# Two-layer decoder trunk: SGU and causal-attention mixers, DeepNorm, gated embeddings

A Trainium2 kernel in Tile, and a series of changes to it. Each change is traced through the code, then its result is given.

The kernel runs two layers over 256 tokens and 2048 features, mostly with features on the partitions and tokens along the free dimension. The operands of the large matmuls are split into a float32r part and its remainder, and three of the four cross products are summed, either per 128-feature column (`column_units`) or per token block (`row_unit`). `load_weights` brings weight chunks by DMA into `wr` tiles and splits them into three `wh`/`wl` slots, ahead of the matmuls that `weights` serves in chunk order. `after` adds the projected mixer output to the residual rows in `R`, normalises them with statistics taken by matmuls into `st` and `rb`, and adds a sigmoid gate times a projected embedding. Tile derives the waits from tile accesses and hands out 18 `t2`, 21 `t4` and 8 `bank` slots, while `tick` issues deferred work between matmul units.

## The reference

~~~python
import jax, jax.numpy as jnp
from jax import lax
import numpy as np
D_MODEL = 2048
BATCH = 1
SEQ = 256
DEPTH = 2
N_MIXERS = 2
N_A_LAYERS = (DEPTH + 1) // 2
N_B_LAYERS = DEPTH // 2
BRANCH_WIDTH = D_MODEL
SGU_CHUNK = 128
SGU_GROUPS = 16
SGU_GROUP_WIDTH = BRANCH_WIDTH // SGU_GROUPS
MOBA_HEADS = 16
MOBA_HEAD_DIM = BRANCH_WIDTH // MOBA_HEADS
MOBA_BLOCK = 256
MOBA_TOP_K = 3
MOBA_Q_CHUNK = 16
PLE_DIM = 256
LN_EPS = 1e-5
DEEPNORM_ALPHA = (2 * DEPTH) ** 0.25
DEEPNORM_BETA = (8 * DEPTH) ** -0.25
kernel_name = "hybrid_sgu_moba_deepnorm_ple"
def layer_norm(x, g, b):
    xf = x.astype(jnp.float32)
    mu = jnp.mean(xf, axis=-1, keepdims=True)
    var = jnp.mean(jnp.square(xf - mu), axis=-1, keepdims=True)
    y = (xf - mu) * lax.rsqrt(var + LN_EPS)
    return (y * g.astype(jnp.float32) + b.astype(jnp.float32)).astype(x.dtype)
def sgu_mixer(x, w_in, v_g, v_b, w_s, b_s):
    B, S, _ = x.shape
    W = BRANCH_WIDTH
    h = x @ w_in
    uv = jax.nn.gelu(h[..., :2 * W])
    z = h[..., 2 * W:]
    u, v = uv[..., :W], uv[..., W:]
    v = layer_norm(v, v_g, v_b)
    nc = S // SGU_CHUNK
    v = v.reshape(B, nc, SGU_CHUNK, SGU_GROUPS, SGU_GROUP_WIDTH)
    causal = jnp.tril(jnp.ones((SGU_CHUNK, SGU_CHUNK), dtype=bool))
    w_causal = jnp.where(causal[None], w_s, jnp.zeros_like(w_s))
    s = jnp.einsum('gts,bnsgc->bntgc', w_causal, v) + b_s.T[None, None, :, :, None]
    s = s.reshape(B, S, W)
    return u * s * jax.nn.silu(z)
def moba_mixer(x, w_in):
    B, S, _ = x.shape
    H, hd, BLK, QC = MOBA_HEADS, MOBA_HEAD_DIM, MOBA_BLOCK, MOBA_Q_CHUNK
    h = x @ w_in
    q, k, v, z = jnp.split(h, 4, axis=-1)
    def heads(t):
        return t.reshape(B, S, H, hd).transpose(0, 2, 1, 3)
    q = heads(q) * (hd ** -0.5)
    k, v = heads(k), heads(v)
    nb = -(-S // BLK)
    pad = ((0, 0), (0, 0), (0, nb * BLK - S), (0, 0))
    k_blocks = jnp.pad(k, pad).reshape(B, H, nb, BLK, hd)
    v_blocks = jnp.pad(v, pad).reshape(B, H, nb, BLK, hd)
    k_mean = jnp.mean(k_blocks, axis=3)
    n_sel = min(MOBA_TOP_K, nb)
    blk_ids = jnp.arange(nb)
    b_ix = jnp.arange(B)[:, None, None, None]
    h_ix = jnp.arange(H)[None, :, None, None]
    neg_inf = jnp.float32(-jnp.inf)
    def chunk(c):
        q0 = c * QC
        qc = lax.dynamic_slice_in_dim(q, q0, QC, axis=2)
        own = q0 // BLK
        gate = jnp.einsum('bhqd,bhnd->bhqn', qc, k_mean).astype(jnp.float32)
        gate = jnp.where((blk_ids < own)[None, None, None, :], gate, neg_inf)
        _, idx = lax.top_k(gate, n_sel)
        slot_valid = jnp.repeat(jnp.arange(n_sel) < own, BLK)
        k_sel = k_blocks[b_ix, h_ix, idx].reshape(B, H, QC, n_sel * BLK, hd)
        v_sel = v_blocks[b_ix, h_ix, idx].reshape(B, H, QC, n_sel * BLK, hd)
        s_sel = jnp.einsum('bhqd,bhqkd->bhqk', qc, k_sel).astype(jnp.float32)
        s_sel = jnp.where(slot_valid[None, None, None, :], s_sel, neg_inf)
        k_own = lax.dynamic_slice_in_dim(k_blocks, own, 1, axis=2)[:, :, 0]
        v_own = lax.dynamic_slice_in_dim(v_blocks, own, 1, axis=2)[:, :, 0]
        s_own = jnp.einsum('bhqd,bhkd->bhqk', qc, k_own).astype(jnp.float32)
        q_pos = q0 + jnp.arange(QC)
        k_pos = own * BLK + jnp.arange(BLK)
        s_own = jnp.where((k_pos[None, :] <= q_pos[:, None])[None, None], s_own, neg_inf)
        probs = jax.nn.softmax(jnp.concatenate([s_sel, s_own], axis=-1), axis=-1).astype(v.dtype)
        o = jnp.einsum('bhqk,bhqkd->bhqd', probs[..., :n_sel * BLK], v_sel)
        o = o + jnp.einsum('bhqk,bhkd->bhqd', probs[..., n_sel * BLK:], v_own)
        return o
    out = lax.map(chunk, jnp.arange(S // QC))
    out = out.transpose(1, 0, 3, 2, 4).reshape(B, S, H * hd)
    return out * jax.nn.silu(z)
def setup_inputs(seed: int = 0) -> dict:
    key = jax.random.key(seed)
    ks = jax.random.split(key, 14)
    D, W = D_MODEL, BRANCH_WIDTH
    f32 = jnp.float32
    x = jax.random.normal(ks[0], (BATCH, SEQ, D), f32)
    p = jax.random.normal(ks[1], (DEPTH, BATCH, SEQ, PLE_DIM), f32)
    w_in_a = jax.random.normal(ks[2], (N_A_LAYERS, D, 3 * W), f32) * D ** -0.5
    sgu_norm_g = 1.0 + 0.05 * jax.random.normal(ks[3], (N_A_LAYERS, W), f32)
    sgu_norm_b = 0.05 * jax.random.normal(ks[4], (N_A_LAYERS, W), f32)
    w_s = jax.random.normal(ks[5], (N_A_LAYERS, SGU_GROUPS, SGU_CHUNK, SGU_CHUNK), f32) * SGU_CHUNK ** -0.5
    b_s = 1.0 + 0.1 * jax.random.normal(ks[6], (N_A_LAYERS, SGU_GROUPS, SGU_CHUNK), f32)
    w_in_b = jax.random.normal(ks[7], (N_B_LAYERS, D, 4 * W), f32) * D ** -0.5
    w_out = jax.random.normal(ks[8], (DEPTH, W, D), f32) * (W ** -0.5 * DEEPNORM_BETA)
    ln_g = 1.0 + 0.05 * jax.random.normal(ks[9], (DEPTH, D), f32)
    ln_b = 0.05 * jax.random.normal(ks[10], (DEPTH, D), f32)
    w_ple_gate = jax.random.normal(ks[11], (DEPTH, D, D), f32) * D ** -0.5
    w_ple_proj = jax.random.normal(ks[12], (DEPTH, PLE_DIM, D), f32) * PLE_DIM ** -0.5
    return {"x": x, "p": p, "w_in_a": w_in_a, "sgu_norm_g": sgu_norm_g,
            "sgu_norm_b": sgu_norm_b, "w_s": w_s, "b_s": b_s, "w_in_b": w_in_b,
            "w_out": w_out, "ln_g": ln_g, "ln_b": ln_b,
            "w_ple_gate": w_ple_gate, "w_ple_proj": w_ple_proj}
def reference(x, p, w_in_a, sgu_norm_g, sgu_norm_b, w_s, b_s, w_in_b,
              w_out, ln_g, ln_b, w_ple_gate, w_ple_proj):
    for i in range(DEPTH):
        j = i // N_MIXERS
        if i % N_MIXERS == 0:
            y = sgu_mixer(x, w_in_a[j], sgu_norm_g[j], sgu_norm_b[j], w_s[j], b_s[j])
        else:
            y = moba_mixer(x, w_in_b[j])
        y = y @ w_out[i]
        x = layer_norm(DEEPNORM_ALPHA * x + y, ln_g[i], ln_b[i])
        x = x + jax.nn.sigmoid(x @ w_ple_gate[i]) * (p[i] @ w_ple_proj[i])
    return x
_drawn_inputs = setup_inputs
def setup_inputs(seed=0):
    import zlib
    import numpy as np
    out = dict(_drawn_inputs(seed))
    spreads = {}
    factors = {'sgu_norm_g': 23.188, 'sgu_norm_b': 22.864, 'b_s': 5.06}
    for name, (base, spread) in spreads.items():
        noise = np.random.default_rng([zlib.crc32(name.encode()), seed]).standard_normal(out[name].shape)
        drawn = base * np.exp(spread * noise) if base else spread * noise
        out[name] = __import__('jax').numpy.asarray(drawn.astype(out[name].dtype))
    for name, factor in factors.items():
        out[name] = (out[name] * factor).astype(out[name].dtype)
    return out
~~~

## The kernel

This version passes the check below.

~~~python
from contextlib import ExitStack
import concourse.bass as bass
import concourse.tile as tile
from concourse import mybir
from concourse._compat import with_exitstack
from concourse.masks import make_identity
F32 = mybir.dt.float32
F32R = mybir.dt.float32r
AF = mybir.ActivationFunctionType
ALU = mybir.AluOpType
P = 128
D = 2048
S = 256
KT = D // P
NM = S // P
NS = D // 512
PLE = 256
DEPTH = 2
EPS = 1e-5
ALPHA = (2 * DEPTH) ** 0.25
HD = 128
QK_SCALE = HD ** -0.5
MASKED = -3.0e38
AHEAD = 2
WARM = 8
PP_AHEAD = (1, 2)
PP_MID = 2
ON_POOL = (2, 4, 6)
PARTS = 2
NT4 = 21
NT2 = 18
def f32(ap):
    return ap.bitcast(F32)
@with_exitstack
def decoder_trunk(ctx: ExitStack, tc: tile.TileContext, xT, pT, wv_a, wu_a, wz_a, w_sT, b_s,
                  wv_b, wqkz_b, w_out, w_gate, w_proj, cols, out):
    nc = tc.nc
    consts = ctx.enter_context(tc.tile_pool(name="consts", bufs=1))
    wpool = ctx.enter_context(tc.tile_pool(name="wpool", bufs=3))
    act = ctx.enter_context(tc.tile_pool(name="act", bufs=1))
    small = ctx.enter_context(tc.tile_pool(name="small", bufs=4))
    psum = ctx.enter_context(tc.tile_pool(name="psum", bufs=8, space=bass.MemoryType.PSUM))
    def t2(name):
        return act.tile([P, 512], F32, name=name, tag="t2", bufs=NT2)
    def t4(name):
        return act.tile([P, 1024], F32R, name=name, tag="t4", bufs=NT4)
    def bank(name):
        return psum.tile([P, 512], F32, name=name, tag="bank", bufs=8)
    def in2(t):
        return t.rearrange("p (i s) -> p i s", i=2)
    def split(src, n="s", g=2):
        t = t4(n).rearrange("p (g h s) -> p g h s", g=g, h=2)
        src = src.rearrange("p (g s) -> p g s", g=g)
        nc.scalar.activation(t[:, :, 0, :], src, AF.Copy)
        nc.vector.tensor_sub(t[:, :, 1, :], src, f32(t[:, :, 0, :]))
        return t
    def of_two(t):
        return [t[:, i] for i in range(2)]
    chunks = [wv_a[k] for k in range(KT)] + [wu_a[f] for f in range(KT)] + [wz_a[f] for f in range(KT)]
    for i in range(DEPTH):
        if i == 1:
            chunks += [wv_b[h, c] for h in range(2) for c in range(KT // 2)]
            chunks += [wqkz_b[j * KT + h] for h in range(KT) for j in range(2)]
            chunks += [wqkz_b[2 * KT + f] for f in range(KT)]
        chunks += [w_out[i, f] for f in range(KT)]
        chunks += [w_proj[i, h] for h in range(2)]
        chunks += [w_gate[i, f] for f in range(KT)]
    ready = []
    taken = [0]
    def load_weights():
        src = chunks[len(ready)]
        hi = wpool.tile([P, D], F32R, name="wh", tag="wh")
        lo = wpool.tile([P, D], F32R, name="wl", tag="wl")
        parts = 4 if len(ready) < 3 else PARTS
        n = D // parts
        for i in range(parts):
            c = slice(i * n, (i + 1) * n)
            raw = wpool.tile([P, D // PARTS], F32, name="wr", tag="wr", bufs=4)[:, 0:n]
            nc.sync.dma_start(raw, src[:, c])
            nc.scalar.activation(hi[:, c], raw, AF.Copy)
            nc.vector.tensor_sub(lo[:, c], raw, f32(hi[:, c]))
        ready.append((hi, lo))
    def weights(ahead=AHEAD):
        while len(ready) < min(taken[0] + 1 + ahead, len(chunks)):
            load_weights()
        taken[0] += 1
        hl, ready[taken[0] - 1] = ready[taken[0] - 1], None
        return hl
    ident = consts.tile([P, P], F32, name="ident")
    make_identity(nc, ident)
    ones = consts.tile([P, P], F32R, name="ones")
    nc.gpsimd.memset(f32(ones), 1.0)
    avg = consts.tile([P, P], F32R, name="avg")
    nc.gpsimd.memset(f32(avg), 1.0 / D)
    half = consts.tile([P, NM], F32, name="half")
    nc.gpsimd.memset(half, -0.5)
    col = consts.tile([P, 6, KT], F32, name="col")
    nc.gpsimd.dma_start(col, cols)
    causal = consts.tile([P, 3, P], F32, name="causal")
    nc.gpsimd.memset(causal, 0.0)
    for b in (0, 2):
        nc.gpsimd.affine_select(out=causal[:, b, :], in_=causal[:, b, :], pattern=[[-1, P]],
                                compare_op=ALU.is_ge, fill=MASKED, base=0, channel_multiplier=1)
    later = []
    def at(units, f, *args):
        later.append([units, f, args])
    def tick():
        due = [t for t in later if t[0] <= 1]
        later[:] = [[n - 1, f, a] for n, f, a in later if n > 1]
        for _, f, a in due:
            f(*a)
    def column_units(n, xs, step=KT, joined=False):
        ps = [bank("f") for _ in range(n)]
        ws_ = []
        for k0 in range(0, KT, step):
            for u in range(n):
                if k0 == 0:
                    ws_.append([t.rearrange("p (k c) -> p k c", k=KT) for t in weights()])
                wh, wl = ws_[u]
                for k in range(k0, k0 + step):
                    lh = (ps[u][:, 0:S], wl[:, k, :], xs[k][:, 0, :])
                    if joined:
                        ms = [(ps[u][:, 0:S], wh[:, k, :], xs[k][:, h, :]) for h in range(2)] + [lh]
                    else:
                        ms = [(ps[u], wh[:, k, :], xs[k].rearrange("p h s -> p (h s)"))]
                        ms.insert(k < KT - 1, lh)
                    for j, m in enumerate(ms):
                        nc.tensor.matmul(*m, start=k == 0 and j == 0,
                                         stop=k == KT - 1 and j == len(ms) - 1, skip_group_check=True)
                if k0 + step == KT:
                    tick()
        return ps
    def halves_sum(o, ps):
        nc.scalar.activation(o, ps[:, 0:S], AF.Copy)
        nc.vector.tensor_add(o, o, ps[:, S:2 * S])
    def row_unit(banks, ks, xs, order=None):
        NN = len(banks[0])
        wh, wl = (t.rearrange("p (k n c) -> p k n c", k=len(ks), n=NN) for t in weights())
        def three(i, m, ns):
            k = ks[i]
            c = slice(m * P, (m + 1) * P)
            xh, xl = xs[k][:, 0, c], xs[k][:, 1, c]
            for n in ns:
                nc.tensor.matmul(banks[m][n], xh, wh[:, i, n, :], start=k == 0, stop=False)
                nc.tensor.matmul(banks[m][n], xh, wl[:, i, n, :], start=False, stop=False)
            for n in ns:
                nc.tensor.matmul(banks[m][n], xl, wh[:, i, n, :], start=False, stop=k == KT - 1)
        if order:
            for m, n in order:
                for i in range(len(ks)):
                    three(i, m, [n])
        else:
            for i in range(len(ks)):
                for m in range(NM):
                    three(i, m, range(NN))
        tick()
    warm = bank("warm")
    for _ in range(WARM):
        nc.tensor.matmul(warm[:, 0:P], ident, ident, start=True, stop=True)
    xs = [None] * KT
    def load_x(k):
        raw = t2("xr")
        nc.sync.dma_start(in2(raw), xT[:, k:k + 2, :])
        xs[k:k + 2] = of_two(split(raw, "x"))
    ws, bs, q4 = [None] * 4, [None] * 4, [None] * 4
    def load_mixing(j):
        raw = t2("wsr")
        c = slice(j * 512, (j + 1) * 512)
        nc.sync.dma_start(raw, w_sT[:, c])
        nc.gpsimd.affine_select(out=raw, in_=raw, pattern=[[0, 4], [1, P]], compare_op=ALU.is_ge,
                                fill=0.0, base=0, channel_multiplier=-1)
        ws[j] = split(raw, "ws", 4)
        bs[j] = t2("bs")
        nc.sync.dma_start(bs[j], b_s[c].partition_broadcast(P))
    def mixing_bias(j):
        rp = bank("rs")
        rp4 = rp.rearrange("p (g t) -> p g t", g=4)
        nc.tensor.matmul(rp4, ones, ws[j][:, :, 0, :], start=True, stop=False)
        nc.tensor.matmul(rp4, ones, ws[j][:, :, 1, :], start=False, stop=True)
        q4[j] = t2("q4")
        for i in range(4):
            c = slice(i * P, (i + 1) * P)
            nc.vector.scalar_tensor_tensor(q4[j][:, c], rp[:, c], col[:, 1, 4 * j + i:4 * j + i + 1],
                                           bs[j][:, c], op0=ALU.mult, op1=ALU.add)
    load_x(0)
    for j in range(4):
        at(5 + 2 * j, load_mixing, j)
    vb = [[bank("v") for _ in range(NS)] for _ in range(NM)]
    for k in range(KT):
        row_unit(vb, (k,), xs, [(m, n) for m in range(NM) for n in range(NS)] if k == KT - 1 else None)
        if k % 2 == 0 and k + 2 < KT:
            load_x(k + 2)
    v = [[None] * NS for _ in range(NM)]
    vst = small.tile([P, NM, NS, 6], F32, name="vst")
    vmv = small.tile([P, NM, 2], F32, name="vmv")
    vs = [[None] * NS for _ in range(NM)]
    for m in range(NM):
        for n in range(NS):
            v[m][n] = t2("v")
            nc.scalar.activation(v[m][n], vb[m][n], AF.Gelu_apprx_tanh)
            nc.vector.bn_stats(vst[:, m, n, :], v[m][n])
        nc.vector.bn_aggr(vmv[:, m, :], vst[:, m])
    vrs = small.tile([P, NM], F32, name="vrs")
    nc.vector.tensor_scalar(vrs, vmv[:, :, 1], EPS, None, op0=ALU.add)
    nc.gpsimd.tensor_tensor(vrs, vrs, half, op=ALU.pow)
    def norm_v(n):
        for m in range(NM):
            nc.vector.tensor_scalar(v[m][n], v[m][n], vmv[:, m, 0:1], vrs[:, m:m + 1],
                                    op0=ALU.subtract, op1=ALU.mult)
            vs[m][n] = split(v[m][n], "vn", 1)[:, 0]
    us = [None] * (KT // 2)
    def spatial(f):
        s = t2("s")
        for i in range(2):
            g = 2 * f + i
            sp = bank("sp").rearrange("p (m h t) -> p m h t", m=NM, h=2)
            w = ws[g // 4][:, g % 4]
            for m in range(NM):
                vh, vl = (vs[m][g // 4][:, j, (g % 4) * P:(g % 4 + 1) * P] for j in range(2))
                nc.tensor.matmul(sp[:, m], vh, w, start=True, stop=False, skip_group_check=True)
                nc.tensor.matmul(sp[:, m, 0, :], vl, w[:, 0, :], start=False, stop=True,
                                 skip_group_check=True)
            q = q4[g // 4][:, (g % 4) * P:(g % 4 + 1) * P]
            o = s[:, i * S:(i + 1) * S].rearrange("p (m t) -> p m t", m=NM)
            nc.vector.scalar_tensor_tensor(o, sp[:, :, 0, :], col[:, 0, g:g + 1],
                                           q[:, None, :].to_broadcast([P, NM, P]), op0=ALU.mult, op1=ALU.add)
            nc.vector.scalar_tensor_tensor(o, sp[:, :, 1, :], col[:, 0, g:g + 1], o,
                                           op0=ALU.mult, op1=ALU.add)
        nc.vector.tensor_mul(us[f], us[f], s)
    def feature_pairs(emit, xs, first=1, n=KT // 2):
        for j in range(n):
            t = t2("fp")
            ps = []
            if j == 0 and first > 1:
                ps = column_units(2, xs, first)
            for i in range(2):
                b = ps[i] if ps else column_units(1, xs)[0]
                halves_sum(t[:, i * S:(i + 1) * S], b)
            emit(j, t)
    for n in range(NS):
        at(2 * n + 1, norm_v, n)
        at(2 * n + 2, mixing_bias, n)
    for f in range(KT // 2):
        at(2 * f + 5, spatial, f)
    def gelu_u(j, t):
        nc.scalar.activation(t, t, AF.Gelu_apprx_tanh)
        us[j] = t
    feature_pairs(gelu_u, xs)
    def gated(o):
        br = []
        def emit(j, t):
            nc.scalar.activation(t, t, AF.Silu)
            nc.vector.tensor_mul(t, t, o[j])
            br.extend(of_two(split(t, "b")))
        feature_pairs(emit, xs)
        return br
    br = gated(us)
    def after(i, br, R):
        ps_ = t2("pr")
        nc.sync.dma_start(in2(ps_), pT[i])
        pk = of_two(split(ps_, "p"))
        acc = t2("acc")
        sd, sq = acc[:, 0:S], acc[:, S:2 * S]
        def rows(f):
            return R[f // 2][:, (f % 2) * S:(f % 2 + 1) * S]
        acc0 = t2("acc0")
        c0 = acc0[:, 0:S]
        shift = acc0[:, S:2 * S]
        H = KT // 2
        def square(f, q):
            nc.scalar.activation(q, rows(f), AF.Square)
        def gather(f):
            if f == 0:
                square(f, sq)
                nc.vector.tensor_copy(sd, rows(0))
            else:
                q = t2("q")[:, 0:S]
                square(f, q)
                nc.vector.tensor_add(sd, sd, rows(f))
                nc.vector.tensor_add(sq, sq, q)
        first = column_units(2, br, 8)
        for f in range(H):
            ps = first[f] if f < 2 else column_units(1, br)[0]
            r = rows(f)
            nc.vector.scalar_tensor_tensor(r, r, ALPHA, ps[:, 0:S], op0=ALU.mult, op1=ALU.add)
            nc.vector.tensor_add(r, r, ps[:, S:2 * S])
            if f == 1:
                nc.vector.tensor_add(c0, rows(0), rows(1))
            elif f:
                nc.vector.tensor_add(c0, c0, rows(f))
        ch = t4("ch")
        nc.scalar.activation(ch[:, 0:S], c0, AF.Copy)
        nc.vector.tensor_sub(ch[:, S:2 * S], c0, f32(ch[:, 0:S]))
        for f in range(H, KT):
            last = f == KT - 1
            ps = column_units(1, br, joined=last)[0]
            if f == H:
                cb = bank("cb")
                nc.tensor.matmul(cb[:, 0:S], avg, ch[:, 0:S], start=True, stop=False)
                nc.tensor.matmul(cb[:, 0:S], avg, ch[:, S:2 * S], start=False, stop=True)
                nc.scalar.activation(shift, cb[:, 0:S], AF.Copy, scale=2.0)
            r = rows(f)
            if f == H:
                nc.vector.scalar_tensor_tensor(r, r, ALPHA, shift, op0=ALU.mult, op1=ALU.subtract)
            nc.vector.tensor_add(r, r, ps[:, 0:S])
            if not last:
                nc.vector.tensor_add(r, r, ps[:, S:2 * S])
                n = rows(f + 1)
                nc.vector.scalar_tensor_tensor(n, n, ALPHA, shift, op0=ALU.mult, op1=ALU.subtract)
                for o in ([f - H, f] if f < KT - 2 else [f - H, H - 1, f]):
                    if o < H:
                        nc.vector.tensor_sub(rows(o), rows(o), shift)
                    gather(o)
        q = t2("q")[:, 0:S]
        square(KT - 1, q)
        st, rb = bank("st"), bank("rb")
        for j, (d_, q_) in enumerate(((sd, sq), (rows(KT - 1), q))):
            for u, src in enumerate((d_, q_)):
                for m in range(NM):
                    nc.tensor.matmul(st[:, 2 * m + u:2 * m + u + 1], src[:, m * P:(m + 1) * P], f32(avg[:, 0:1]),
                                     start=j + u + m == 0, stop=j == 1, skip_group_check=True)
            nc.tensor.matmul(rb[:, 0:S], f32(avg), d_, start=j == 0, stop=j == 1)
        mu = t2("mu")[:, 0:S]
        nc.scalar.activation(mu, rb[:, 0:S], AF.Copy)
        st2 = st[:, 0:2 * NM].rearrange("p (m u) -> p m u", u=2)
        rv = small.tile([P, NM], F32, name="rv")
        nc.scalar.activation(rv, st2[:, :, 0], AF.Square)
        nc.vector.scalar_tensor_tensor(rv, st2[:, :, 1], EPS, rv, op0=ALU.add, op1=ALU.subtract)
        nc.gpsimd.tensor_tensor(rv, rv, half, op=ALU.pow)
        diag = t2("diag")[:, 0:S]
        for m in range(NM):
            nc.vector.tensor_scalar(diag[:, m * P:(m + 1) * P], ident, rv[:, m:m + 1], None, op0=ALU.mult)
        pp = []
        wp = []
        def embed(j):
            if j % 4 == 0:
                wp[:] = [t.rearrange("p (k c) -> p k c", k=2) for t in weights(PP_AHEAD[j // 4])]
            wh, wl = wp
            ps = bank("pp")
            for u in range(2):
                o = ps[:, u * S:(u + 1) * S]
                c = slice(((2 * j + u) % 8) * P, ((2 * j + u) % 8 + 1) * P)
                for k in range(2):
                    nc.tensor.matmul(o, wh[:, k, c], pk[k][:, 0, :], start=k == 0, stop=False)
                    nc.tensor.matmul(o, wh[:, k, c], pk[k][:, 1, :], start=False, stop=False)
                    nc.tensor.matmul(o, wl[:, k, c], pk[k][:, 0, :], start=False, stop=k == 1)
            pp.append(t2("pp"))
            nc.scalar.activation(pp[j], ps, AF.Copy)
        for j in range(PP_MID):
            embed(j)
        nc.tensor.matmul(rb[:, S:2 * S], f32(ones), diag, start=True, stop=True, skip_group_check=True)
        rstd = rb[:, S:2 * S]
        gcol, bcol = col[:, 2 + 2 * i], col[:, 3 + 2 * i]
        xn = []
        def norm_pair(j):
            r2 = in2(R[j])
            (nc.gpsimd if j in ON_POOL else nc.vector).tensor_sub(r2, r2, mu[:, None, :].to_broadcast([P, 2, S]))
            t = t4("xn").rearrange("p (g h s) -> p g h s", g=2, h=2)
            for u in range(2):
                k = 2 * j + u
                g, b = gcol[:, k:k + 1], bcol[:, k:k + 1]
                nc.vector.scalar_tensor_tensor(r2[:, u, :], r2[:, u, :], g, rstd, op0=ALU.mult, op1=ALU.mult)
                nc.scalar.activation(t[:, u, 0, :], r2[:, u, :], AF.Identity, bias=b)
                nc.vector.scalar_tensor_tensor(t[:, u, 1, :], r2[:, u, :], b, f32(t[:, u, 0, :]),
                                               op0=ALU.add, op1=ALU.subtract)
            xn.extend(of_two(t))
        for j in range(KT // 2):
            norm_pair(j)
            if PP_MID + j < KT // 2:
                embed(PP_MID + j)
        xo = []
        def emit(j, t):
            nc.scalar.activation(t, t, AF.Sigmoid)
            nc.vector.tensor_mul(t, t, pp[j])
            for u in range(2):
                finish(2 * j + u, t[:, u * S:(u + 1) * S])
            if i < DEPTH - 1:
                xo.extend(of_two(split(R[j], "x2")))
        def finish(f, t):
            r = rows(f)
            nc.vector.scalar_tensor_tensor(r, r, bcol[:, f:f + 1], t, op0=ALU.add, op1=ALU.add)
            if i == DEPTH - 1:
                nc.sync.dma_start(out[f * P:(f + 1) * P, :], r)
        if i < DEPTH - 1:
            feature_pairs(emit, xn, 4)
            return xo
        feature_pairs(emit, xn, 4, KT // 2 - 1)
        for f in (KT - 2, KT - 1):
            ps = column_units(1, xn, joined=True)[0][:, 0:S]
            t = t2("sg")[:, 0:S]
            nc.scalar.activation(t, ps, AF.Sigmoid)
            nc.vector.tensor_mul(t, t, pp[f // 2][:, (f % 2) * S:(f % 2 + 1) * S])
            finish(f, t)
    x0 = [t2("x0") for _ in range(KT // 2)]
    for j in range(KT // 2):
        nc.sync.dma_start(in2(x0[j]), xT[:, 2 * j:2 * j + 2, :])
    xs = after(0, br, x0)
    vk = [[None] * NS for _ in range(NM)]
    order = [(m, n) for m in range(NM) for n in range(2)]
    for h in range(2):
        banks = [[bank("y") for _ in range(2)] for _ in range(NM)]
        for c in range(KT // 2):
            row_unit(banks, (2 * c, 2 * c + 1), xs, order if c == KT // 2 - 1 else None)
        for m, n in order:
            vk[m][2 * h + n] = split(banks[m][n], "vk", 1)[:, 0]
    oT = [None] * (KT // 2)
    blocks = (slice(0, P), slice(P, 3 * P))
    w3 = slice(0, 3 * P)
    def scores(h, qk):
        qh, ql = qk[:, 0, 0, :], qk[:, 0, 1, :]
        kh, kl = qk[:, 1, 0, :], qk[:, 1, 1, :]
        c0, c1 = slice(0, P), slice(P, S)
        sc = bank("sc")
        o = sc.rearrange("p (a b) -> p a b", b=P)[:, 0:4:3, :]
        nc.tensor.matmul(o, qh[:, c0], qk[:, 1, :, c0], start=True, stop=False, skip_group_check=True)
        nc.tensor.matmul(sc[:, c0], ql[:, c0], kh[:, c0], start=False, stop=True, skip_group_check=True)
        o = sc[:, blocks[1]]
        nc.tensor.matmul(o, qh[:, c1], kh, start=True, stop=False, skip_group_check=True)
        nc.tensor.matmul(o, qh[:, c1], kl, start=False, stop=False, skip_group_check=True)
        nc.tensor.matmul(o, ql[:, c1], kh, start=False, stop=True, skip_group_check=True)
        s = t2("sm")
        nc.vector.tensor_add(s[:, w3], sc[:, w3], causal.rearrange("p a b -> p (a b)"))
        nc.vector.tensor_add(s[:, c0], s[:, c0], sc[:, 3 * P:4 * P])
        mx = small.tile([P, NM], F32, name="mx")
        sm = small.tile([P, NM], F32, name="sum")
        for m in range(NM):
            nc.vector.tensor_reduce(mx[:, m:m + 1], s[:, blocks[m]], axis=mybir.AxisListType.X, op=ALU.max)
        nc.vector.tensor_scalar(mx, mx, -QK_SCALE, None, op0=ALU.mult)
        for m in range(NM):
            nc.scalar.activation(s[:, blocks[m]], s[:, blocks[m]], AF.Exp, scale=QK_SCALE,
                                 bias=mx[:, m:m + 1], accum_out=sm[:, m:m + 1])
        nc.vector.reciprocal(sm, sm)
        for m in range(NM):
            nc.vector.tensor_scalar(s[:, blocks[m]], s[:, blocks[m]], sm[:, m:m + 1], None, op0=ALU.mult)
        at(2, probs, h, s)
    def probs(h, s):
        tp = bank("pt")
        for b in range(3):
            nc.tensor.transpose(tp[:, b * P:(b + 1) * P], s[:, b * P:(b + 1) * P], ident)
        p = t4("pb").rearrange("p (h s) -> p h s", h=2)
        nc.scalar.activation(p[:, 0, w3], tp[:, w3], AF.Copy)
        nc.vector.tensor_sub(p[:, 1, w3], tp[:, w3], f32(p[:, 0, w3]))
        at(1, values, h, p)
    def values(h, p):
        ov = bank("ov")
        hc = slice((h % 4) * HD, (h % 4 + 1) * HD)
        c0, c1 = slice(0, S), slice(2 * P, 3 * P)
        steps = ((0, c0, 0, p[:, 0, c0]), (0, c0, 0, p[:, 1, c0]), (0, c0, 1, p[:, 0, c0]),
                 (1, slice(P, 3 * P), 0, p[:, :, c1]), (1, slice(P, S), 1, p[:, 0, c1]))
        for j, (m, n, a, b) in enumerate(steps):
            nc.tensor.matmul(ov[:, n], vk[m][h // 4][:, a, hc], b, start=j == 0, stop=j == 4,
                             skip_group_check=True)
        if h % 2 == 0:
            oT[h // 2] = t2("o")
        o = oT[h // 2][:, (h % 2) * S:(h % 2 + 1) * S]
        nc.scalar.activation(o, ov[:, 0:S], AF.Copy)
        nc.vector.tensor_add(o[:, P:S], o[:, P:S], ov[:, S:3 * P])
    def head(h, t):
        at(1, scores, h, split(t, "qk"))
    for h in range(KT):
        t = t2("qk")
        for j in range(2):
            halves_sum(t[:, j * S:(j + 1) * S], column_units(1, xs)[0])
        head(h, t)
    br = gated(oT)
    after(1, br, x0)
def kernel(x, p, w_in_a, sgu_norm_g, sgu_norm_b, w_s, b_s, w_in_b, w_out, ln_g, ln_b,
           w_ple_gate, w_ple_proj):
    import numpy as np
    import concourse.bacc as bacc
    from concourse.bass_utils import run_bass_kernel_spmd
    def lay(a):
        return np.ascontiguousarray(np.asarray(a))
    def by_column(w):
        w = np.asarray(w)
        return lay(w.reshape(w.shape[0] // P, P, w.shape[1] // P, P).transpose(2, 1, 0, 3)).reshape(
            w.shape[1] // P, P, -1)
    def by_half(w):
        w = np.asarray(w)
        return lay(w.reshape(w.shape[0] // (2 * P), 2, P, 2, D // 2).transpose(3, 0, 2, 1, 4)).reshape(
            2, w.shape[0] // (2 * P), P, D)
    x, p, w_in_a, w_in_b = (np.asarray(a) for a in (x, p, w_in_a, w_in_b))
    wa, wb = w_in_a[0], w_in_b[0]
    def tiles_of(a):
        a = np.asarray(a)
        return a.reshape(-1, KT, P).transpose(2, 0, 1)
    ln_g, ln_b = np.asarray(ln_g), np.asarray(ln_b)
    vecs = np.stack([np.asarray(sgu_norm_g)[0], np.asarray(sgu_norm_b)[0], ln_g[0], ln_b[0], ln_g[1], ln_b[1]])
    arrays = {
        "xT": lay(x[0].T.reshape(KT, P, S).transpose(1, 0, 2)),
        "pT": lay(p[:, 0].transpose(0, 2, 1).reshape(DEPTH, PLE // P, P, S).transpose(0, 2, 1, 3)),
        "wv_a": lay(wa[:, D:2 * D].reshape(KT, P, D)),
        "wu_a": by_column(wa[:, :D]),
        "wz_a": by_column(wa[:, 2 * D:]),
        "w_sT": lay(np.asarray(w_s)[0].transpose(2, 0, 1).reshape(P, KT * P)),
        "b_s": lay(np.asarray(b_s)[0].reshape(-1)),
        "wv_b": by_half(wb[:, 2 * D:3 * D]),
        "wqkz_b": by_column(np.concatenate([wb[:, :2 * D], wb[:, 3 * D:]], axis=1)),
        "w_out": np.stack([by_column(w) for w in np.asarray(w_out)]),
        "w_gate": np.stack([by_column(w) for w in np.asarray(w_ple_gate)]),
        "w_proj": np.stack([by_half(w)[:, 0] for w in np.asarray(w_ple_proj)]),
        "cols": lay(tiles_of(vecs)),
    }
    nc = bacc.Bacc("TRN2", target_bir_lowering=False, num_devices=1)
    args = [nc.dram_tensor(f"in_{k}", a.shape, mybir.dt.from_np(a.dtype), kind="ExternalInput").ap()
            for k, a in arrays.items()]
    o = nc.dram_tensor("out", (D, S), F32, kind="ExternalOutput").ap()
    with tile.TileContext(nc) as tc:
        decoder_trunk(tc, *args, o)
    r = run_bass_kernel_spmd(nc, [{f"in_{k}": a for k, a in arrays.items()}], core_ids=[0])
    return lay(r.results[0]["out"].T).reshape(1, S, D)
~~~

## The check

Each version is built for the chip and then run in the instruction-level simulator with its race detector on. The run must end, and the outputs must be finite and agree with the reference within bounds. A version can fail by a data race (a PSUM bank conflict among them), a semaphore race, a deadlock, NaN or inf, wrong values, a read of memory that it has not written, or a refusal by the build. The simulator fills memory that was never written with NaN and refuses most reads of bytes that still belong to an earlier tile. Tile gives a tile its slot at its first write; tiles of one tag take their slots in the order in which the code first writes them, while other ready work may be reordered; a deadlock over slots is found when the kernel is built.

## Change 1, to the kernel above

~~~diff
--- before.py
+++ after.py
@@ -318,7 +318,7 @@
             for u, src in enumerate((d_, q_)):
                 for m in range(NM):
                     nc.tensor.matmul(st[:, 2 * m + u:2 * m + u + 1], src[:, m * P:(m + 1) * P], f32(avg[:, 0:1]),
-                                     start=j + u + m == 0, stop=j == 1, skip_group_check=True)
+                                     start=j == 0, stop=j == 1, skip_group_check=True)
             nc.tensor.matmul(rb[:, 0:S], f32(avg), d_, start=j == 0, stop=j == 1)
         mu = t2("mu")[:, 0:S]
         nc.scalar.activation(mu, rb[:, 0:S], AF.Copy)
@@ -445,16 +445,20 @@
         ov = bank("ov")
         hc = slice((h % 4) * HD, (h % 4 + 1) * HD)
         c0, c1 = slice(0, S), slice(2 * P, 3 * P)
-        steps = ((0, c0, 0, p[:, 0, c0]), (0, c0, 0, p[:, 1, c0]), (0, c0, 1, p[:, 0, c0]),
-                 (1, slice(P, 3 * P), 0, p[:, :, c1]), (1, slice(P, S), 1, p[:, 0, c1]))
-        for j, (m, n, a, b) in enumerate(steps):
-            nc.tensor.matmul(ov[:, n], vk[m][h // 4][:, a, hc], b, start=j == 0, stop=j == 4,
-                             skip_group_check=True)
+        vh, vl = (vk[0][h // 4][:, j, hc] for j in range(2))
+        nc.tensor.matmul(ov[:, 0:S], vh, p[:, 0, c0], start=True, stop=False, skip_group_check=True)
+        nc.tensor.matmul(ov[:, 0:S], vh, p[:, 1, c0], start=False, stop=False, skip_group_check=True)
+        nc.tensor.matmul(ov[:, 0:S], vl, p[:, 0, c0], start=False, stop=True, skip_group_check=True)
+        vh, vl = (vk[1][h // 4][:, j, hc] for j in range(2))
+        nc.tensor.matmul(ov[:, S:2 * S].rearrange("p (h s) -> p h s", h=2), vh, p[:, :, c1],
+                         start=True, stop=False, skip_group_check=True)
+        nc.tensor.matmul(ov[:, S:S + P], vl, p[:, 0, c1], start=False, stop=True, skip_group_check=True)
         if h % 2 == 0:
             oT[h // 2] = t2("o")
         o = oT[h // 2][:, (h % 2) * S:(h % 2 + 1) * S]
         nc.scalar.activation(o, ov[:, 0:S], AF.Copy)
-        nc.vector.tensor_add(o[:, P:S], o[:, P:S], ov[:, S:3 * P])
+        for a in (2, 3):
+            nc.vector.tensor_add(o[:, P:S], o[:, P:S], ov[:, a * P:(a + 1) * P])
     def head(h, t):
         at(1, scores, h, split(t, "qk"))
     for h in range(KT):
~~~

The change starts every `j == 0` matmul into `st` with `start=True`, and in `values` gives the second key block its own group in `ov[:, S:2 * S]`, summed by two adds. Two things are to be checked: whether every column of `st` sums its `j == 0` and `j == 1` products, and whether `ov[:, 0:S]` keeps its finished sum when the second group starts.

The four `j == 0` matmuls write columns 0, 2, 1 and 3 of the one bank `st`, in that order, each on 128 partitions and now each with `start=True`. The PSUM page of the Trainium skill says that such a matmul clears the written bits of its whole 2 KiB bank on the quadrants it writes, and not the data. After column 3 only that column's bit is set. In pass `j == 1`, columns 0, 2 and 1 find clear bits and are overwritten with the products of `rows(KT - 1)` or, in column 1, of its square. Only column 3 adds. The 15 tiles summed in `sd` and `sq` are lost from three columns.

In `values`, `ov[:, 0:S]` has its third and last product before the second group starts. That start clears bits, the data stays, and the two adds read columns 256:512, all written. This place holds.

For `m == 0`, `rv` is built from one feature tile of 16 divided by `D`. The variance is about a sixteenth and its power -0.5 about four times too large. `diag` carries that into `rstd`, so tokens 0 to 127 are scaled wrongly.

Verdict: it gives wrong values.

Result: the version gave wrong values.

~~~text
output 0 (1, 256, 2048): relative error 2.151e+00 (under 2e-2 is asked for); farthest at (0, 103, 444): 18.425731658935547 for 2.6793148517608643
~~~

## Change 2, to the kernel above

~~~diff
--- before.py
+++ after.py
@@ -118,15 +118,11 @@
                     ws_.append([t.rearrange("p (k c) -> p k c", k=KT) for t in weights()])
                 wh, wl = ws_[u]
                 for k in range(k0, k0 + step):
+                    hh = (ps[u], wh[:, k, :], xs[k].rearrange("p h s -> p (h s)"))
                     lh = (ps[u][:, 0:S], wl[:, k, :], xs[k][:, 0, :])
-                    if joined:
-                        ms = [(ps[u][:, 0:S], wh[:, k, :], xs[k][:, h, :]) for h in range(2)] + [lh]
-                    else:
-                        ms = [(ps[u], wh[:, k, :], xs[k].rearrange("p h s -> p (h s)"))]
-                        ms.insert(k < KT - 1, lh)
-                    for j, m in enumerate(ms):
-                        nc.tensor.matmul(*m, start=k == 0 and j == 0,
-                                         stop=k == KT - 1 and j == len(ms) - 1, skip_group_check=True)
+                    for j, m in enumerate((hh, lh) if k < KT - 1 else (lh, hh)):
+                        nc.tensor.matmul(*m, start=k == 0 and j == 0, stop=k == KT - 1 and j == 1,
+                                         skip_group_check=True)
                 if k0 + step == KT:
                     tick()
         return ps
~~~

The change removes the `joined` branch of `column_units`, so every call issues the same two matmuls per `k`, one over all of `ps[u]` and one over its first half. Two things are to be checked: whether the last unit in `after` receives all three partial products in what it reads, and whether `ps` in the closing `KT - 2`, `KT - 1` loop holds the complete sum.

For each `k`, `hh` adds `wh` times the high part to columns 0:256 of `ps[u]` and `wh` times the low part to columns 256:512, while `lh` adds to columns 0:256. At `f == KT - 1`, `if not last:` skips the add of `ps[:, S:2 * S]`. The row gets two of three products. The absent one multiplies only what `split` leaves after subtracting the float32r copy from its source, which is a rounding remainder. It is absent from one feature tile of 16 in each layer, and its size against the products that are summed is that of the rounding.

The closing loop reads `[0][:, 0:S]`, so tiles 14 and 15 of layer 1 lose from their gates the product with the remainder that `norm_pair` writes into `t[:, u, 1, :]`. There a sigmoid of slope at most 1/4 follows. Its sum is complete except for that remainder.

At `k == 0`, `hh` comes first and its `start` covers all 512 columns, the only start in the bank. Columns 0:256 are therefore written and accumulated before they are read, and columns 256:512 go unread here. The loss is one of precision, and no unwritten column is read.

Verdict: it passes the check.

Result: the version passed the check.

## Change 3, to the kernel above

~~~diff
--- before.py
+++ after.py
@@ -370,27 +370,17 @@
                 embed(PP_MID + j)
         xo = []
         def emit(j, t):
-            nc.scalar.activation(t, t, AF.Sigmoid)
-            nc.vector.tensor_mul(t, t, pp[j])
-            for u in range(2):
-                finish(2 * j + u, t[:, u * S:(u + 1) * S])
+            for c in ([slice(0, 512)] if i < DEPTH - 1 else [slice(0, S), slice(S, 2 * S)]):
+                nc.scalar.activation(t[:, c], t[:, c], AF.Sigmoid)
+                nc.vector.tensor_mul(t[:, c], t[:, c], pp[j][:, c])
+                nc.vector.tensor_add(R[j][:, c], R[j][:, c], t[:, c])
             if i < DEPTH - 1:
                 xo.extend(of_two(split(R[j], "x2")))
-        def finish(f, t):
-            r = rows(f)
-            nc.vector.scalar_tensor_tensor(r, r, bcol[:, f:f + 1], t, op0=ALU.add, op1=ALU.add)
-            if i == DEPTH - 1:
-                nc.sync.dma_start(out[f * P:(f + 1) * P, :], r)
-        if i < DEPTH - 1:
-            feature_pairs(emit, xn, 4)
-            return xo
-        feature_pairs(emit, xn, 4, KT // 2 - 1)
-        for f in (KT - 2, KT - 1):
-            ps = column_units(1, xn, joined=True)[0][:, 0:S]
-            t = t2("sg")[:, 0:S]
-            nc.scalar.activation(t, ps, AF.Sigmoid)
-            nc.vector.tensor_mul(t, t, pp[f // 2][:, (f % 2) * S:(f % 2 + 1) * S])
-            finish(f, t)
+            else:
+                for u in range(2):
+                    nc.sync.dma_start(out[(2 * j + u) * P:(2 * j + u + 1) * P, :], R[j][:, u * S:(u + 1) * S])
+        feature_pairs(emit, xn, 4)
+        return xo
     x0 = [t2("x0") for _ in range(KT // 2)]
     for j in range(KT // 2):
         nc.sync.dma_start(in2(x0[j]), xT[:, 2 * j:2 * j + 2, :])
@@ -445,16 +435,20 @@
         ov = bank("ov")
         hc = slice((h % 4) * HD, (h % 4 + 1) * HD)
         c0, c1 = slice(0, S), slice(2 * P, 3 * P)
-        steps = ((0, c0, 0, p[:, 0, c0]), (0, c0, 0, p[:, 1, c0]), (0, c0, 1, p[:, 0, c0]),
-                 (1, slice(P, 3 * P), 0, p[:, :, c1]), (1, slice(P, S), 1, p[:, 0, c1]))
-        for j, (m, n, a, b) in enumerate(steps):
-            nc.tensor.matmul(ov[:, n], vk[m][h // 4][:, a, hc], b, start=j == 0, stop=j == 4,
-                             skip_group_check=True)
+        vh, vl = (vk[0][h // 4][:, j, hc] for j in range(2))
+        nc.tensor.matmul(ov[:, 0:S], vh, p[:, 0, c0], start=True, stop=False, skip_group_check=True)
+        nc.tensor.matmul(ov[:, 0:S], vh, p[:, 1, c0], start=False, stop=False, skip_group_check=True)
+        nc.tensor.matmul(ov[:, 0:S], vl, p[:, 0, c0], start=False, stop=True, skip_group_check=True)
+        vh, vl = (vk[1][h // 4][:, j, hc] for j in range(2))
+        nc.tensor.matmul(ov[:, S:2 * S].rearrange("p (h s) -> p h s", h=2), vh, p[:, :, c1],
+                         start=True, stop=False, skip_group_check=True)
+        nc.tensor.matmul(ov[:, S:S + P], vl, p[:, 0, c1], start=False, stop=True, skip_group_check=True)
         if h % 2 == 0:
             oT[h // 2] = t2("o")
         o = oT[h // 2][:, (h % 2) * S:(h % 2 + 1) * S]
         nc.scalar.activation(o, ov[:, 0:S], AF.Copy)
-        nc.vector.tensor_add(o[:, P:S], o[:, P:S], ov[:, S:3 * P])
+        for a in (2, 3):
+            nc.vector.tensor_add(o[:, P:S], o[:, P:S], ov[:, a * P:(a + 1) * P])
     def head(h, t):
         at(1, scores, h, split(t, "qk"))
     for h in range(KT):
~~~

The change replaces `finish` and the closing joined units with adds into `R[j]` inside `emit`, and regroups the `ov` matmuls in `values`. Two things are to be checked: whether `R[j]` contains every term of the normalised row, `bcol` included, once `t` is added, and whether `ov` holds complete sums in all four column blocks when they are read.

`norm_pair` subtracts `mu` from `R[j]` and then multiplies it in place by `g` and `rstd`. The column `b` from `bcol` enters only the `xn` tile `t` of `norm_pair`, through `bias=b` for the high part and `op0=ALU.add` for the low part. So `xn` holds the bias and `R[j]` does not. The new `emit` runs `tensor_add` of `R[j]` and `t`, and `t` is the sigmoid times `pp[j]`. No remaining line adds `bcol` to `R[j]`.

In `values`, columns 0:256 of `ov` take three products. Columns 256:384 take `vh` and `vl` times the high part, and columns 384:512 take `vh` times the low part. The second `start=True` clears written bits and not data, as the PSUM page of the Trainium skill states. All four blocks are complete when read.

The first place breaks. The reference adds `ln_b` inside `layer_norm`, before the gated term. Here layer 0 hands `R[j]` without it to `xo` and to the next residual, and layer 1 sends `R[j]` without it to `out`. With `ln_b` drawn as 0.05 times a normal against outputs of order one, the result is off by about five percent.

Verdict: it gives wrong values.

Result: the version gave wrong values.

~~~text
output 0 (1, 256, 2048): relative error 5.974e-02 (under 2e-2 is asked for); farthest at (0, 188, 1915): 0.7250795364379883 for 0.4633580446243286
~~~

## Change 4, to the kernel above

~~~diff
--- before.py
+++ after.py
@@ -22,10 +22,11 @@
 QK_SCALE = HD ** -0.5
 MASKED = -3.0e38
 AHEAD = 2
-WARM = 8
+WARM = 6
 PP_AHEAD = (1, 2)
-PP_MID = 2
-ON_POOL = (2, 4, 6)
+PP_MID = 3
+POOL_LO = (1,)
+IL = 4
 PARTS = 2
 NT4 = 21
 NT2 = 18
@@ -56,6 +57,7 @@
         return t
     def of_two(t):
         return [t[:, i] for i in range(2)]
+    on_pool = set()
     chunks = [wv_a[k] for k in range(KT)] + [wu_a[f] for f in range(KT)] + [wz_a[f] for f in range(KT)]
     for i in range(DEPTH):
         if i == 1:
@@ -64,6 +66,7 @@
             chunks += [wqkz_b[2 * KT + f] for f in range(KT)]
         chunks += [w_out[i, f] for f in range(KT)]
         chunks += [w_proj[i, h] for h in range(2)]
+        on_pool.update(len(chunks) + f for f in POOL_LO)
         chunks += [w_gate[i, f] for f in range(KT)]
     ready = []
     taken = [0]
@@ -78,7 +81,7 @@
             raw = wpool.tile([P, D // PARTS], F32, name="wr", tag="wr", bufs=4)[:, 0:n]
             nc.sync.dma_start(raw, src[:, c])
             nc.scalar.activation(hi[:, c], raw, AF.Copy)
-            nc.vector.tensor_sub(lo[:, c], raw, f32(hi[:, c]))
+            (nc.gpsimd if len(ready) in on_pool else nc.vector).tensor_sub(lo[:, c], raw, f32(hi[:, c]))
         ready.append((hi, lo))
     def weights(ahead=AHEAD):
         while len(ready) < min(taken[0] + 1 + ahead, len(chunks)):
@@ -140,11 +143,13 @@
             k = ks[i]
             c = slice(m * P, (m + 1) * P)
             xh, xl = xs[k][:, 0, c], xs[k][:, 1, c]
+            first, last = k == 0, k == KT - 1
             for n in ns:
-                nc.tensor.matmul(banks[m][n], xh, wh[:, i, n, :], start=k == 0, stop=False)
-                nc.tensor.matmul(banks[m][n], xh, wl[:, i, n, :], start=False, stop=False)
+                nc.tensor.matmul(banks[m][n], xh, wh[:, i, n, :], start=first, stop=False)
             for n in ns:
-                nc.tensor.matmul(banks[m][n], xl, wh[:, i, n, :], start=False, stop=k == KT - 1)
+                nc.tensor.matmul(banks[m][n], xl, wh[:, i, n, :], start=False, stop=False)
+            for n in ns:
+                nc.tensor.matmul(banks[m][n], xh, wl[:, i, n, :], start=False, stop=last)
         if order:
             for m, n in order:
                 for i in range(len(ks)):
@@ -160,8 +165,19 @@
     xs = [None] * KT
     def load_x(k):
         raw = t2("xr")
-        nc.sync.dma_start(in2(raw), xT[:, k:k + 2, :])
-        xs[k:k + 2] = of_two(split(raw, "x"))
+        if k:
+            nc.sync.dma_start(in2(raw), xT[:, k:k + 2, :])
+            xs[k:k + 2] = of_two(split(raw, "x"))
+            return
+        t = t4("x").rearrange("p (k h s) -> p k h s", k=2, h=2)
+        for i in range(2):
+            c = raw[:, i * S:(i + 1) * S]
+            nc.sync.dma_start(c, xT[:, i, :])
+            nc.scalar.activation(t[:, i, 0, :], c, AF.Copy)
+            nc.vector.tensor_sub(t[:, i, 1, :], c, f32(t[:, i, 0, :]))
+            xs[i] = t[:, i]
+            if i == 0:
+                load_weights()
     ws, bs, q4 = [None] * 4, [None] * 4, [None] * 4
     def load_mixing(j):
         raw = t2("wsr")
@@ -187,7 +203,12 @@
         at(5 + 2 * j, load_mixing, j)
     vb = [[bank("v") for _ in range(NS)] for _ in range(NM)]
     for k in range(KT):
-        row_unit(vb, (k,), xs, [(m, n) for m in range(NM) for n in range(NS)] if k == KT - 1 else None)
+        order = None
+        if k < 2:
+            order = [(m, n) for n in range(NS) for m in range(NM)]
+        elif k == KT - 1:
+            order = [(m, n) for m in range(NM) for n in range(NS)]
+        row_unit(vb, (k,), xs, order)
         if k % 2 == 0 and k + 2 < KT:
             load_x(k + 2)
     v = [[None] * NS for _ in range(NM)]
@@ -354,7 +375,7 @@
         xn = []
         def norm_pair(j):
             r2 = in2(R[j])
-            (nc.gpsimd if j in ON_POOL else nc.vector).tensor_sub(r2, r2, mu[:, None, :].to_broadcast([P, 2, S]))
+            nc.vector.tensor_sub(r2, r2, mu[:, None, :].to_broadcast([P, 2, S]))
             t = t4("xn").rearrange("p (g h s) -> p g h s", g=2, h=2)
             for u in range(2):
                 k = 2 * j + u
@@ -382,9 +403,9 @@
             if i == DEPTH - 1:
                 nc.sync.dma_start(out[f * P:(f + 1) * P, :], r)
         if i < DEPTH - 1:
-            feature_pairs(emit, xn, 4)
+            feature_pairs(emit, xn, IL)
             return xo
-        feature_pairs(emit, xn, 4, KT // 2 - 1)
+        feature_pairs(emit, xn, IL, KT // 2 - 1)
         for f in (KT - 2, KT - 1):
             ps = column_units(1, xn, joined=True)[0][:, 0:S]
             t = t2("sg")[:, 0:S]
~~~

The change reorders the `row_unit` matmuls, splits the first `load_x` around a `load_weights` call, moves some subtractions between engines, and raises `PP_MID` to 3. Two things are to be checked: whether `weights` still hands each reader its own chunk after the call inside `load_x`, and whether the `t2` and `bank` slots can be freed in order with three `embed` calls before `norm_pair`.

`load_weights` takes `chunks[len(ready)]` and appends it. Inside `load_x(0)` the list is empty, so it loads chunk 0. The first `weights()` then wants three entries, loads chunks 1 and 2, and returns `ready[0]`. Index and `taken` stay in step, three chunks fill the three `wh`/`wl` slots, and chunk 3 is asked for after the matmuls of chunk 0 are issued. Every reader gets its own chunk.

Before `norm_pair(0)` the `t2` tiles are eight of `R`, `acc`, `acc0`, the last `q`, `mu`, `diag` and three `pp`: 16 of 18. The five later `pp` tiles need the two free slots and three of those of `acc`, `acc0`, `q` and `diag`, whose last readers stand earlier in the code. In PSUM, `st`, `rb` and three `pp` banks make 5 of 8, and each `pp` bank is freed by its own scalar copy. Nothing waits on later code.

In `row_unit` each bank still starts once, at `k == 0`, and the stop sits on the new last product. The gpsimd subtraction touches only SBUF tiles, and `len(ready)` there is the index of the chunk being loaded.

Verdict: it passes the check.

Result: the version passed the check.

## Change 5, to the kernel above

~~~diff
--- before.py
+++ after.py
@@ -318,7 +318,7 @@
             for u, src in enumerate((d_, q_)):
                 for m in range(NM):
                     nc.tensor.matmul(st[:, 2 * m + u:2 * m + u + 1], src[:, m * P:(m + 1) * P], f32(avg[:, 0:1]),
-                                     start=j + u + m == 0, stop=j == 1, skip_group_check=True)
+                                     start=j == 0, stop=j == 1, skip_group_check=True)
             nc.tensor.matmul(rb[:, 0:S], f32(avg), d_, start=j == 0, stop=j == 1)
         mu = t2("mu")[:, 0:S]
         nc.scalar.activation(mu, rb[:, 0:S], AF.Copy)
@@ -454,7 +454,8 @@
             oT[h // 2] = t2("o")
         o = oT[h // 2][:, (h % 2) * S:(h % 2 + 1) * S]
         nc.scalar.activation(o, ov[:, 0:S], AF.Copy)
-        nc.vector.tensor_add(o[:, P:S], o[:, P:S], ov[:, S:3 * P])
+        for a in (2, 3):
+            nc.vector.tensor_add(o[:, P:S], o[:, P:S], ov[:, a * P:(a + 1) * P])
     def head(h, t):
         at(1, scores, h, split(t, "qk"))
     for h in range(KT):
~~~

The change starts every `j == 0` matmul into `st` with `start=True`, and in `values` replaces the one add from `ov` with adds of column blocks 2 and 3. Two things are to be checked: whether each column of `st` sums its products from both `j` passes, and whether the entries of `steps` write every column of `ov` that the two adds read.

Pass `j == 0` writes columns 0, 2, 1 and 3 of bank `st`, each with `start=True`. By the PSUM page of the Trainium skill each one clears the written bits of the whole bank, so only column 3 keeps its bit. In pass `j == 1` columns 0, 2 and 1 are overwritten and lose the sums of `sd` and `sq`. This is a fault, but it gives only wrong numbers, which the comparison after the run would show.

In `values` the entries of `steps` write `ov` at `c0`, columns 0:256, at `slice(P, 3 * P)`, columns 128:384, and at `slice(P, S)`, columns 128:256. Nothing writes columns 384:512. The add with `a == 3` reads `ov[:, 3 * P:4 * P]`, exactly those columns.

`ov` sits in one of the eight `bank` slots, through which the `f` tiles of `column_units` also pass, written across all 512 columns unless `joined`. The unwritten block still belongs to an earlier tile of its slot, and the simulator refuses the read during layer 1, before any output is compared. On a chip the old bytes would be added into `o`.

Verdict: it reads memory that it has not written, or goes out of bounds.

Result: the version read memory that it had not written, or went out of bounds.

~~~text
RuntimeError: Attempt to read data for psum tensor ov_5251 (id: 122) accessed memory that's potentially conflicting with
  - f_4975 (line 48, id: 114)
~~~
